# A change to a kernel

A Trainium2 kernel in raw Bass. Each change is traced through the code before it is run; then its result is given, and at the end why.

## The inputs

From the reference program:

~~~python
D_MODEL = 1024
BATCH = 1
SEQ = 512
DEPTH = 2
N_A_LAYERS = DEPTH // 2
N_B_LAYERS = DEPTH - N_A_LAYERS
LRU_WIDTH = D_MODEL
LRU_BLOCKS = 8
LRU_BLOCK_W = LRU_WIDTH // LRU_BLOCKS
CONV_W = 4
LRU_C = 8.0
N_HEADS = 8
HEAD_DIM = D_MODEL // N_HEADS // 2
V_DIM = 2 * HEAD_DIM
QK_WIDTH = N_HEADS * 2 * HEAD_DIM
V_WIDTH = N_HEADS * V_DIM
D_FF = 4 * D_MODEL
Q_BLOCK = 128
NORM_EPS = 1e-6
SUBLN_EPS = 1e-5
kernel_name = "hawk_yoco_diff_attention_trunk"
_drawn_inputs = setup_inputs
def setup_inputs(seed: int = 0) -> dict:
    key = jax.random.key(seed)
    ks = jax.random.split(key, 24)
    f32 = jnp.float32
    nA, nB = N_A_LAYERS, N_B_LAYERS
    res_scale = (2.0 * DEPTH) ** -0.5
    def nrm(k, shape, fan_in, extra=1.0):
        return jax.random.normal(k, shape, f32) * (fan_in ** -0.5) * extra
    def gain(k, shape):
        return 1.0 + 0.02 * jax.random.normal(k, shape, f32)
    a0 = jax.random.uniform(ks[0], (nA, LRU_WIDTH), f32, 0.9, 0.999)
    s0 = a0 ** (1.0 / LRU_C)
    a_lambda = jnp.log(s0) - jnp.log1p(-s0)
    return {
        "x": jax.random.normal(ks[1], (BATCH, SEQ, D_MODEL), f32),
        "a_norm": gain(ks[2], (nA, D_MODEL)),
        "a_w_in": nrm(ks[3], (nA, D_MODEL, 2 * LRU_WIDTH), D_MODEL),
        "a_b_in": 0.01 * jax.random.normal(ks[4], (nA, 2 * LRU_WIDTH), f32),
        "a_conv_w": nrm(ks[5], (nA, CONV_W, LRU_WIDTH), CONV_W),
        "a_conv_b": 0.01 * jax.random.normal(ks[6], (nA, LRU_WIDTH), f32),
        "a_gate_w": nrm(ks[7], (nA, 2, LRU_BLOCKS, LRU_BLOCK_W, LRU_BLOCK_W), LRU_BLOCK_W),
        "a_gate_b": 0.01 * jax.random.normal(ks[8], (nA, 2, LRU_WIDTH), f32),
        "a_lambda": a_lambda,
        "a_w_out": nrm(ks[9], (nA, LRU_WIDTH, D_MODEL), LRU_WIDTH, res_scale),
        "kv_norm": gain(ks[10], (D_MODEL,)),
        "w_kv": nrm(ks[11], (D_MODEL, QK_WIDTH + V_WIDTH), D_MODEL),
        "b_norm": gain(ks[12], (nB, D_MODEL)),
        "b_w_q": nrm(ks[13], (nB, D_MODEL, QK_WIDTH), D_MODEL),
        "b_lam": 0.1 * jax.random.normal(ks[14], (nB, 4, HEAD_DIM), f32),
        "b_subln": gain(ks[15], (nB, V_DIM)),
        "b_w_o": nrm(ks[16], (nB, V_WIDTH, D_MODEL), V_WIDTH, res_scale),
        "mlp_norm": gain(ks[17], (DEPTH, D_MODEL)),
        "mlp_w1": nrm(ks[18], (DEPTH, D_MODEL, D_FF), D_MODEL),
        "mlp_w2": nrm(ks[19], (DEPTH, D_FF, D_MODEL), D_FF, res_scale),
        "final_norm": gain(ks[20], (D_MODEL,)),
    }
def setup_inputs(seed=0):
    import zlib
    import numpy as np
    out = dict(_drawn_inputs(seed))
    spreads = {}
    factors = {'a_norm': 8.0,
     'a_b_in': 3.252,
     'a_conv_b': 3.303,
     'a_gate_b': 8.0,
     'kv_norm': 26.019,
     'b_norm': 25.632,
     'b_subln': 64.0,
     'mlp_norm': 10.268,
     'final_norm': 8.734,
     'b_lam': 4.408}
    for name, (base, spread) in spreads.items():
        noise = np.random.default_rng([zlib.crc32(name.encode()), seed]).standard_normal(out[name].shape)
        drawn = base * np.exp(spread * noise) if base else spread * noise
        out[name] = __import__('jax').numpy.asarray(drawn.astype(out[name].dtype))
    for name, factor in factors.items():
        out[name] = (out[name] * factor).astype(out[name].dtype)
    return out
~~~

## The kernel

This version passes the check below. Parts that the changes do not touch are left out, as marked.

~~~python
import math
from contextlib import ExitStack
import numpy as np
import concourse.bass as bass
from concourse import mybir
P = 128
D = 1024
S = 512
NCH = D // P
HEADS = 8
HEAD_DIM = D // HEADS // 2
V_DIM = 2 * HEAD_DIM
D_FF = 4 * D
GROUPS = D_FF // D
# ... lines 15 to 17 left out
QB = S // P
# ... lines 19 to 26 left out
IN_ORDER = ("x0", "x1", "x2", "x3", "x4", "y0", "x5", "y1", "x6", "y2", "x7", "y3", "y4", "y5", "y6", "y7")
XT = [IN_ORDER.index(f"x{m}") for m in range(NCH)]
YT = [IN_ORDER.index(f"y{m}") for m in range(NCH)]
T_OUT = len(IN_ORDER)
A11, A12, A22, S1, S2, S3, S4 = range(7)
NOP = 7
HALF = S // 2
PAIRS = NCH // 2
PRODUCTS = ((A11, 0, 0), (S1, 1, 1), (S2, 0, 1), (S4, 0, 1), (S3, 1, 1), (A12, 0, 0), (A22, 1, 0))
FRESH = (0, 1, 5)
FIRST_SUM = (0, 1, 2, 6)
NPROD = len(PRODUCTS)
BANKS_SUM = ((4, 5), (6, 7))
PER = NCH + 2 * NPROD
T_MLP0 = T_OUT + NCH
T_V = T_MLP0 + PER * GROUPS
T_QK = T_V + NCH
T_O = T_QK + 2 * HEADS
T_MLP1 = T_O + NCH
TILES = T_MLP1 + PER * GROUPS
R_PER = NCH + 2
R_MLP0 = T_MLP0
R_V = R_MLP0 + R_PER * GROUPS
R_MLP1 = R_V + T_MLP1 - T_V
B_MLP0 = T_MLP0
B_KV = B_MLP0 + NCH * GROUPS
B_V = B_KV + NCH
SHIFT = T_V - B_V
B_MLP1 = T_MLP1 - SHIFT
assert R_V == B_V
def up_tile(layer, g, m):
    return (T_MLP0, T_MLP1)[layer] + PER * g + m
def down_tile(layer, g, p):
    return up_tile(layer, g, NCH + p)
def up_bank(layer, g, m):
    return (B_MLP0, B_MLP1)[layer] + NCH * g + m
def ring_tile(t):
    for layer, (t0, r0) in enumerate(((T_MLP0, R_MLP0), (T_MLP1, R_MLP1))):
        if t0 <= t < t0 + PER * GROUPS:
            g, n = divmod(t - t0, PER)
            if n < NCH:
                return r0 + R_PER * g + n
            n = n - NCH - 2 * PRODUCTS.index((A12, 0, 0))
            return r0 + R_PER * g + NCH + n if n in (0, 1) else None
    return t if t < T_MLP0 else t - SHIFT
RING_TILES = [t for t in range(TILES) if ring_tile(t) is not None]
assert [ring_tile(t) for t in RING_TILES] == list(range(len(RING_TILES)))
HALVES = (slice(0, S), slice(S, D))
LOADS = ((0, 1, 2, 3, 4, 10, 5, 11, 12, 13, 6, 14, 7, 15, 8, 9),
         (0, 1, 10, 11, 12, 2, 13, 14, 3, 15, 4, 5, 6, 7, 8, 9))
KV_ORDER = (4, 5, 6, 7, 0, 1, 2, 3)
# ... lines 78 to 81 left out
O_KV = O_U0 + 3 * PAIRS * GROUPS
# ... lines 83 to 86 left out
def o_pair(layer, g, j):
    return (O_U0, O_U1)[layer] + 3 * (PAIRS * g + j)
N_A, N_M0, N_KV, N_M1 = range(4)
# ... lines 90 to 101 left out
RING = 4
WARM_UP = 2
RAWS = 2
OPEN = 3
OPEN_ATT = 4
def build(nc, x_t, weights, gate_weights, vectors, lam_vecs, final_gain, out):
# ... lines 108 to 112 left out
    with keep:
        def sb(name, shape, dt, stack=keep):
            return stack.enter_context(nc.sbuf_tensor(name, shape, dt))
        def sem(name):
            return keep.enter_context(nc.semaphore(name))
        x = sb("x", [P, NCH, S], F32)
        w_raw = sb("w_raw", [P, RAWS, TILE], F32)
# ... lines 120 to 124 left out
        h_hi = sb("h_hi", [P, NCH, S], F32R)
# ... lines 126 to 179 left out
        scale2 = sb("scale2", [P, QB], F32)
        row_sq = sb("row_sq", [P, 2, QB], F32)
        row_norm = sb("row_norm", [P, 5, QB], F32)
        ps = keep.enter_context(nc.psum_tensor("ps", [P, 8, S], F32))
# ... lines 184 to 189 left out
        wlo_done = sem("wlo_done")
        tile_done = sem("tile_done")
# ... lines 192 to 238 left out
        b_sum_done = sem("b_sum_done")
        scale_done = sem("scale_done")
        y_read = sem("y_read")
        turned = sem("turned")
        turned_read = sem("turned_read")
        gain_in = sem("gain_in")
        rows_mm = sem("rows_mm")
        row_squares = sem("row_squares")
# ... lines 247 to 250 left out
        gained = sem("gained")
        out_dve = sem("out_dve")
        out_act = sem("out_act")
        stored = sem("stored")
# ... lines 255 to 257 left out
        def col(name, n=0):
            c = COLS[name] + n
            return vec[:, c:c + 1]
# ... lines 261 to 269 left out
        SOURCES = (("b11", None), ("b11", "T1"), ("b11", "T2"), ("b22", None), ("b12", "T3"),
                   (None, None), ("b11", "T4"))
        SUMS = {"T1": 0, "T2": 2, "T3": 4, "T4": 6}
        def sums_done(layer, g, name, half):
            return 2 * 4 * (layer * GROUPS + g) + SUMS[name] + half + 1
        def quarter_loads(layer, g):
            return 16 * (layer * GROUPS + g + 1)
        def sums_read(layer, g, i):
            return NPROD * (layer * GROUPS + g) + i + 1
        block = keep.enter_context(nc.Block())
        @block.sync
        def _(sp):
            def load_half(t, n):
                ks = slice(n * TILE // 2, (n + 1) * TILE // 2)
                sp.dma_start(w_raw[:, t, ks], weights[t][:, ks]).then_inc(half_in[2 * t + n], 16)
            def load_x(m):
                sp.dma_start(x[:, m, :], x_t[m]).then_inc(x_in[m], 16)
# ... lines 287 to 292 left out
            for m in range(2, NCH):
                load_x(m)
            at_tile = 2
            def load_ring(r):
                nonlocal at_tile
                sp.wait_ge(wlo_done, RING_TILES[r - RAWS] + 1)
                sp.dma_start(w_raw[:, r % RAWS, :], weights[at_tile]).then_inc(raw_in[r % RAWS], 16)
                at_tile += 1
            def load_quarter(layer, g, q, half, last_product):
                nonlocal at_tile
                if g:
                    sp.wait_ge(wlo_done, down_tile(layer, g - 1, 2 * last_product + half) + 1)
                elif layer:
                    sp.wait_ge(tile_done, T_MLP1)
                else:
                    sp.wait_ge(olo_done, O_M0)
                sp.dma_start(QUARTERS[q][:, half, :], weights[at_tile]).then_inc(quarter_in[q][half], 16)
                at_tile += 1
            def load_group(layer, g):
                r0 = (R_MLP0, R_MLP1)[layer] + R_PER * g
                for n in LOADS[g > 0]:
                    if n < R_PER:
                        load_ring(r0 + n)
                    else:
                        which, half = divmod(n - R_PER, 2)
                        load_quarter(layer, g, ("b11", "b12", "b22")[which], half, (6, 4, 3)[which])
            for r in range(RAWS, R_MLP0):
                load_ring(r)
            for g in range(GROUPS):
                load_group(0, g)
            for r in range(R_V, R_MLP1):
                load_ring(r)
            for g in range(GROUPS):
# ... lines 326 to 340 stand in the diff
            own.step(nc.gpsimd.memset(ones[:, :], 1.0))
            own.step(nc.gpsimd.memset(three_halves[:, :], 1.5))
            own.step(nc.gpsimd.memset(eps_col[:, :], NORM_EPS))
# ... lines 344 to 348 left out
            for j in range(PAD):
                own.step(nc.gpsimd.tensor_scalar(pad[:, :, j:j + 1].rearrange("p m o -> p (m o)"), b_x, -1.0, 0.0, ALU.mult, ALU.add))
            own.step(nc.gpsimd.tensor_tensor(conv_c[:, :], taps[0], taps[1], ALU.add))
            for j in range(2, CONV_W):
                own.wait()
                own.step(nc.gpsimd.tensor_tensor(conv_c[:, :], conv_c[:, :], taps[j], ALU.add))
# ... lines 355 to 357 left out
            nc.gpsimd.tensor_tensor(conv_c[:, :], conv_c[:, :],
                                    vec[:, COLS["conv_b"]:COLS["conv_b"] + NCH],
                                    ALU.add).then_inc(conv_consts, 1)
            def accumulate(n, chunks=NCH):
                for m in range(chunks):
# ... lines 363 to 368 left out
                    else:
                        nc.gpsimd.tensor_tensor(acc[:, :], acc[:, :], work[:, m % 2, :],
                                                ALU.add).then_inc(acc_done, 1)
# ... lines 372 to 382 left out
            own.wait()
            nc.gpsimd.tensor_scalar(bias[:, :], bias[:, :], SLOPE_0, 0.0, ALU.mult,
                                    ALU.add).then_inc(consts_done, 1)
# ... lines 386 to 393 stand in the diff
        def _(act):
            own = Own(act, act_own)
            def split_hi(t):
# ... lines 397 to 399 left out
                act.wait_ge(raw_in[r % RAWS], 16 * (r // RAWS))
                if t >= RING:
                    act.wait_ge(tile_done, t - RING + 1)
                nc.scalar.activation(w_hi[:, t % RING, :], w_raw[:, r % RAWS, :],
                                     ACT.Copy).then_inc(whi_done, 1)
            def operand_hi(dst, m, gain):
                nc.scalar.activation(dst[:, m, :], x[:, m, :], ACT.Copy,
                                     scale=gain).then_inc(ohi_done, 1)
            def square(n, i, m):
                k = n * NCH + i
                if k >= NCH + 2:
                    act.wait_ge(acc_done, k - NCH - 1)
                nc.scalar.activation(work[:, i % 2, :], x[:, m, :], ACT.Square).then_inc(sq_done, 1)
# ... lines 413 to 464 left out
            def sigmoids(m):
# ... lines 466 to 469 left out
                nc.scalar.activation(lru_x[:, m, :], ps[:, bank_i, :], ACT.Sigmoid,
                                     bias=col("gate_b", NCH + m)).then_inc(gates_act, 1)
# ... lines 472 to 486 left out
            def gelu_of(m):
                act.wait_ge(bank_read, YT[m] + 1)
                nc.scalar.activation(gelu[:, m, :], gelu[:, m, :], ACT.Gelu_apprx_tanh,
                                     bias=col("b_in", NCH + m)).then_inc(gelu_done, 1)
# ... lines 491 to 570 left out
            def residual_step(t, b, n, gains):
                for m in range(NCH):
                    split_hi(t + m + RING)
                    act.wait_ge(bank_read, b + m + 1)
                    operand_hi(h_hi, m, col(gains[0], gains[1] + m))
                    square(n, m, m)
            residual_step(T_OUT, T_OUT, N_M0, ("mlp_norm", 0))
            def mlp_up(layer, g):
                for m in range(NCH):
# ... lines 580 to 585 stand in the diff
                    nc.scalar.activation(work[:, m % 2, :], ps[:, m % RING, :], ACT.Relu).then_inc(bank_read, 1)
                    act.wait_ge(bank_read, up_bank(layer, g, m) + 1)
                    if m > 1 or g:
                        act.wait_ge(olo_done, o_pair(layer, g, j - 1) + 2)
                    nc.scalar.activation(work[:, 2 + m % 2, :], work[:, m % 2, :],
                                         ACT.Square).then_inc(sq_u_done, 1)
                    act.wait_ge(sq_u_done, NCH * (layer * GROUPS + g) + m + 1)
                    if m % 2 == 0:
                        nc.scalar.activation(a_hi[:, j, A11, :], work[:, 2, 0:HALF],
                                             ACT.Copy).then_inc(ohi_done, 1)
                    else:
                        nc.scalar.activation(a_hi[:, j, A12:A22 + 1, :].rearrange("p o s -> p (o s)"),
# ... lines 598 to 604 stand in the diff
                        nc.scalar.activation(a_hi[:, j, S1:, :].rearrange("p o s -> p (o s)"),
                                             a_sum[:, :, :].rearrange("p o s -> p (o s)"),
                                             ACT.Copy).then_inc(ohi_done, 1)
                    if layer and g == 0 and 1 <= m <= 4:
                        for f in (2 * (m - 1), 2 * m - 1):
                            act.wait_ge(turned, NCH + f + 1)
                            tok, half = divmod(f, 2)
                            nc.scalar.activation(y[:, tok, HALVES[half]], ps[:, BANKS_TURN[f % 3], :],
                                                 ACT.Copy).then_inc(turned_read, 1)
            def product_hi(layer, g, p):
                t = down_tile(layer, g, p)
                i, half = divmod(p, 2)
                q, total = SOURCES[i]
                if q is None:
                    split_hi(t)
                    return
                if total is None:
                    act.wait_ge(quarter_in[q][half], quarter_loads(layer, g))
                else:
                    act.wait_ge(b_sum_done, sums_done(layer, g, total, half))
                act.wait_ge(tile_done, t - RING + 1)
                nc.scalar.activation(w_hi[:, t % RING, :], QUARTERS[q][:, half, :],
                                     ACT.Copy).then_inc(whi_done, 1)
            def mlp_down(layer, g, between=()):
                for p in range(2 * NPROD):
                    if p + RING < 2 * NPROD:
                        product_hi(layer, g, p + RING)
                    else:
                        split_hi(down_tile(layer, g, p + RING))
# ... lines 634 to 655 stand in the diff
                operand_hi(u_hi, m, col("b_norm", m))
                split_hi(T_V + m + RING)
                if m == 2:
                    norm_guess(N_KV)
# ... lines 660 to 745 left out
            def row_square(tok, half):
                nonlocal squares_of_rows
                n, squares_of_rows = squares_of_rows, squares_of_rows + 1
                if n >= 4:
                    act.wait_ge(row_squares, n - 3)
                nc.scalar.activation(work[:, n % 4, :], y[:, tok, HALVES[half]], ACT.Square,
                                     accum_out=row_sq[:, half, tok:tok + 1]).then_inc(row_squares, 1)
            def row_guess_of(tok):
                one = slice(tok, tok + 1)
                act.wait_ge(row_sum, tok + 1)
                nc.scalar.activation(row_norm[:, 1, one], row_norm[:, 0, one], ACT.Ln, scale=1.0 / D,
                                     bias=eps_col[:, 0:1]).then_inc(row_ln, 1)
                act.wait_ge(row_ln, tok + 1)
# ... lines 759 to 765 stand in the diff
            def rows_early(p):
                for i, toks, half in ((3, (0, 1), 1), (4, (2, 3), 1), (5, (0, 1), 0)):
                    if p == 2 * i + 2:
                        act.wait_ge(y_read, sums_read(1, GROUPS - 1, i))
                        for tok in toks:
                            row_square(tok, half)
                        if half == 0:
                            for tok in toks:
                                row_guess_of(tok)
# ... lines 775 to 786 stand in the diff
            def split_lo(t):
                if t >= TILES:
                    return
                r = ring_tile(t)
                dve.wait_ge(whi_done, t + 1)
                nc.vector.tensor_tensor(w_lo[:, t % RING, :], w_raw[:, r % RAWS, :],
                                        w_hi[:, t % RING, :], ALU.subtract).then_inc(wlo_done, 1)
# ... lines 794 to 811 left out
            def first_sum(m):
# ... lines 813 to 815 left out
                nc.vector.tensor_tensor(acc[:, :], work[:, 0, :] if m == 1 else acc[:, :],
                                        work[:, m % 4, :], ALU.add).then_inc(sum_done, 1)
# ... lines 818 to 843 left out
            def norm_newton(n):
# ... lines 845 to 851 left out
                if n in (N_M0, N_M1):
                    nc.vector.tensor_tensor(scale2[:, :], rstd_col[:, :], rstd_col[:, :],
                                            ALU.mult).then_inc(scale_done, 1)
# ... lines 855 to 883 left out
            def branch(m):
                t = XT[m]
                dve.wait_ge(tile_done, t + 1)
                nc.vector.tensor_tensor(pad[:, m, PAD:], ps[:, t % RING, :], rstd[:, :],
                                        ALU.mult).then_inc(bank_read, 1)
            def y_scaled(m):
                t = YT[m]
                dve.wait_ge(tile_done, t + 1)
# ... lines 892 to 1026 left out
            def residual_step(t, o0, gains):
                for m in range(NCH):
                    dve.wait_ge(tile_done, t + m + 1)
                    nc.vector.tensor_tensor(x[:, m, :], x[:, m, :], ps[:, (t + m) % RING, :],
                                            ALU.add).then_inc(bank_read, 1)
# ... lines 1032 to 1035 left out
            def pair_lo(layer, g, j, n):
                first, end, src = ((A11, A12, work[:, 2, 0:HALF]), (A12, S1, work[:, 3, :]),
                                   (S1, NOP, a_sum[:, :, :].rearrange("p o s -> p (o s)")))[n]
                dve.wait_ge(ohi_done, o_pair(layer, g, j) + n + 1)
                nc.vector.tensor_tensor(a_lo[:, j, first:end, :].rearrange("p o s -> p (o s)"), src,
                                        a_hi[:, j, first:end, :].rearrange("p o s -> p (o s)"),
                                        ALU.subtract).then_inc(olo_done, 1)
            def pair_sums(layer, g, j):
                even, odd = work[:, 2, :], work[:, 3, :]
                dve.wait_ge(sq_u_done, NCH * (layer * GROUPS + g) + 2 * j + 2)
# ... lines 1046 to 1054 left out
            def weight_sum(layer, g, name, half):
                dve.wait_ge(wlo_done, down_tile(layer, g, {"T1": 0, "T2": 2, "T4": 4}.get(name, 2) + half) + 1)
                if name == "T1":
                    dve.wait_ge(quarter_in["b12"][half], quarter_loads(layer, g))
                    out, a, b = b11, b12, b11[:, half, :]
                elif name == "T2":
                    dve.wait_ge(quarter_in["b22"][half], quarter_loads(layer, g))
                    dve.wait_ge(b_sum_done, sums_done(layer, g, "T1", half))
                    out, a, b = b11, b22, b11[:, half, :]
                elif name == "T3":
                    dve.wait_ge(b_sum_done, sums_done(layer, g, "T2", half))
                    out, a, b = b12, b22, b12[:, half, :]
                else:
                    r = ring_tile(down_tile(layer, g, 2 * 5 + half))
                    dve.wait_ge(raw_in[r % RAWS], 16 * (r // RAWS))
                    dve.wait_ge(b_sum_done, sums_done(layer, g, "T2", half))
                    nc.vector.tensor_tensor(b11[:, half, :], w_raw[:, r % RAWS, :], b11[:, half, :],
                                            ALU.subtract).then_inc(b_sum_done, 1)
                    return
                nc.vector.tensor_tensor(out[:, half, :], a[:, half, :], b, ALU.subtract).then_inc(b_sum_done, 1)
            def product_lo(layer, g, p):
                t = down_tile(layer, g, p)
                q, _ = SOURCES[p // 2]
                if q is None:
                    split_lo(t)
                    return
                dve.wait_ge(whi_done, t + 1)
                nc.vector.tensor_tensor(w_lo[:, t % RING, :], QUARTERS[q][:, p % 2, :],
                                        w_hi[:, t % RING, :], ALU.subtract).then_inc(wlo_done, 1)
            def mlp_up(layer, g):
                for m in range(NCH):
                    t, j = up_tile(layer, g, m), m // 2
                    if m <= RING:
# ... lines 1088 to 1093 stand in the diff
                        pair_lo(layer, g, j, 0)
                    else:
                        pair_sums(layer, g, j)
# ... lines 1097 to 1145 stand in the diff
                nc.vector.tensor_tensor(x[:, m, :], x[:, m, :], ps[:, i, :], ALU.add).then_inc(bank_read, 1)
# ... lines 1147 to 1168 stand in the diff
                    out=lam_tmp[:, :], in0=lam_in[:, 2 * k * HEAD_DIM:(2 * k + 1) * HEAD_DIM],
                    in1=lam_in[:, (2 * k + 1) * HEAD_DIM:(2 * k + 2) * HEAD_DIM], scale=1.0, scalar=0.0,
                    op0=ALU.mult, op1=ALU.add, accum_out=lam_s[:, k:k + 1]).then_inc(lam_prod, 1)
                dve.wait_ge(lam_prod, k + 1)
# ... lines 1173 to 1176 left out
            nc.vector.tensor_scalar(lam_s[:, 6:7], col("subln"), 1.0 - LAM_INIT, None,
# ... lines 1178 to 1181 left out
            for half in range(2):
# ... lines 1183 to 1188 left out
                dve.wait_ge(tile_done, T_V + 4 * half + 4)
# ... lines 1190 to 1193 left out
            def query(h):
                dve.wait_ge(tile_done, T_QK + 2 * h + 1)
# ... lines 1196 to 1198 left out
            def key(h):
                dve.wait_ge(tile_done, T_QK + 2 * h + 2)
# ... lines 1201 to 1218 left out
            def combined(h, j):
# ... lines 1220 to 1228 left out
                nc.vector.scalar_tensor_tensor(out=prob[:, s, 0, 0:n], in0=prob[:, s, 1, 0:n],
                                               scalar=ratio[:, s:s + 1], in1=prob[:, s, 0, 0:n],
                                               op0=ALU.mult, op1=ALU.add).then_inc(prob_done, 1)
            def variance(h):
                first = total[:, h % 2, :, 0:1].rearrange("p q o -> p (q o)")
# ... lines 1234 to 1238 left out
                nc.vector.scalar_tensor_tensor(
                    out=o_stats[:, h % 2, 1, :], in0=o_stats[:, h % 2, 0, :], scalar=1.0 / V_DIM,
                    in1=o_stats[:, h % 2, 3, :], op0=ALU.mult, op1=ALU.add).then_inc(var_done, 1)
            def sub_newton(h):
# ... lines 1243 to 1249 left out
                nc.vector.scalar_tensor_tensor(out=o_stats[:, h % 2, 4, :], in0=tmp, scalar=1.5, in1=g,
                                               op0=ALU.add, op1=ALU.mult).then_inc(sub_rstd, 1)
# ... lines 1252 to 1311 left out
            def row_sum_of(tok):
                one = slice(tok, tok + 1)
                dve.wait_ge(row_squares, (5, 6, 7, 8)[tok])
                nc.vector.tensor_tensor(row_norm[:, 0, one], row_sq[:, 0, one], row_sq[:, 1, one],
                                        ALU.add).then_inc(row_sum, 1)
                dve.wait_ge(row_sum, tok + 1)
                own.step(nc.vector.tensor_scalar(row_norm[:, 2, one], row_norm[:, 0, one], -0.5 / D,
                                                 -0.5 * NORM_EPS, ALU.mult, ALU.add))
            def row_newton(tok):
                one = slice(tok, tok + 1)
                guess = row_norm[:, 1, one]
                dve.wait_ge(row_guess, tok + 1)
                own.wait()
                own.step(nc.vector.scalar_tensor_tensor(out=row_norm[:, 3, one], in0=guess, scalar=guess,
                                                        in1=row_norm[:, 2, one], op0=ALU.mult, op1=ALU.mult))
                own.wait()
                nc.vector.scalar_tensor_tensor(out=row_norm[:, 4, one], in0=row_norm[:, 3, one], scalar=1.5,
                                               in1=guess, op0=ALU.add, op1=ALU.mult).then_inc(row_rstd, 1)
            def normed_rows(tok, cs):
                dve.wait_ge(row_rstd, tok + 1)
# ... lines 1332 to 1355 stand in the diff
                ws = slice(k * P, (k + 1) * P)
                pairs = ((w_hi, hi), (w_hi, lo), (w_lo, hi))
                for n in parts:
                    w, o = pairs[n]
                    ins = nc.tensor.matmul(ps[:, bank, :], w[:, slot, ws], o[:, k, :],
# ... lines 1361 to 1366 left out
            def tile(t, free, hi, lo, o=None):
# ... lines 1368 to 1372 left out
                ins.then_inc(tile_done, 1)
            def open_tiles(t0, n, hi, lo, o, lag=0):
                for step in range(NCH + lag):
                    for t in range(t0, t0 + n):
# ... lines 1377 to 1383 left out
                        if k == NCH - 1:
                            ins.then_inc(tile_done, 1)
# ... lines 1386 to 1410 left out
            for k in range(NCH):
                for t in range(2):
# ... lines 1413 to 1418 left out
                    if k == NCH - 1:
                        ins.then_inc(tile_done, 1)
            gates_after = {4: (0,), 5: (1, 2), 6: (3,), 7: (4,), 9: (5,), 10: (6,), 12: (7,)}
            for t in range(2, T_OUT):
# ... lines 1423 to 1429 left out
                ins.then_inc(tile_done, 1)
# ... lines 1431 to 1435 left out
            def mlp_up(layer, g):
                for m in range(NCH):
# ... lines 1438 to 1443 left out
                    ins.then_inc(tile_done, 1)
# ... lines 1445 to 1449 left out
            def turn_x(f):
# ... lines 1451 to 1453 left out
                if f >= 3:
                    pe.wait_ge(turned_read, f - 2)
# ... lines 1456 to 1473 left out
            def mlp_down(layer, g):
                for i, (op, _, _) in enumerate(PRODUCTS):
                    if (layer, g, i) == (0, GROUPS - 1, NPROD - 1):
                        pe.wait_ge(bank_read, B_KV)
                        pe.wait_ge(consts_done, 2)
                        pe.wait_ge(y_read, sums_read(layer, g, 4))
                        for n in range(4):
                            turn_y(n)
                    for half in range(2):
                        t = down_tile(layer, g, 2 * i + half)
                        pe.wait_ge(wlo_done, t + 1)
                        if half == 0:
                            if i >= 2:
                                pe.wait_ge(y_read, sums_read(layer, g, i - 2))
                            elif g:
                                pe.wait_ge(y_read, sums_read(layer, g - 1, (6, 5)[i]))
                            elif i == 1:
                                pe.wait_ge(scale_done, layer + 1)
                            if (layer, g, i) == (1, 0, 0):
                                pe.wait_ge(turned_read, 2 * QB)
                        last = (layer, g, i, half) == (1, GROUPS - 1, NPROD - 1, 1)
                        steps = [(jj, n) for n in range(2) for jj in range(2)] if last else [
                            (jj, n) for jj in range(2) for n in range(2)]
                        for jj, n in steps:
                            if i < 2 and n == 0:
                                pe.wait_ge(olo_done, o_pair(layer, g, 2 * half + jj) + (1, 3)[i])
                            ins = product_passes(BANKS_SUM[i % 2][n], t % RING, op, half, jj, n,
                                                 i in FRESH and half == 0 and jj == 0,
                                                 half == 1 and jj == 1, i not in FRESH)
                            if last and jj == 1:
                                ins.then_inc(rows_mm, 1)
                        if not last:
                            ins.then_inc(tile_done, 1)
# ... lines 1507 to 1509 left out
            for half in range(2):
                for s in range(4):
                    t = T_V + half * 4 + s
                    tile_starts(t, B_KV + 4)
                    if half == 1 and s == 0:
                        pe.wait_ge(bank_read, B_V)
                        pe.wait_ge(rstd_done, N_KV + 2)
                    for kk in range(2):
                        i = 2 * s + kk
                        k = KV_ORDER[i]
                        if half == 0:
                            pe.wait_ge(olo_done, O_KV + i + 1)
                        cs = slice(kk * S, (kk + 1) * S)
                        for tok in range(QB):
                            ts = slice(tok * P, (tok + 1) * P)
                            for n, (o, w) in enumerate(((h_hi, w_hi), (h_lo, w_hi), (h_hi, w_lo))):
# ... lines 1526 to 1532 stand in the diff
                    ins.then_inc(tile_done, 1)
                    if half == 0 and s == 2:
                        pe.wait_ge(bank_read, B_V)
                        stats(N_KV)
            def kq_part(h, part):
                which, quarter = divmod(part, 4)
                t = T_QK + 2 * h + which
                if quarter == 0:
                    tile_starts(t, t - 1 - SHIFT if h else B_V + 4)
                for k in (2 * quarter, 2 * quarter + 1):
                    if which == 0:
                        ins = passes(1, t % RING, u_hi, u_lo, k)
                    else:
                        ins = passes(0, t % RING, h_hi, h_lo, k)
                if quarter == 3:
                    ins.then_inc(tile_done, 1)
            def scores(h, j):
# ... lines 1550 to 1552 left out
                if j == 0:
                    pe.wait_ge(bank_read, T_QK - SHIFT + 2 * h + 2)
# ... lines 1555 to 1592 left out
            def output_part(t, chunks):
                for k in chunks:
# ... lines 1595 to 1600 left out
                    if k == HEADS - 1:
                        ins.then_inc(tile_done, 1)
# ... lines 1603 to 1605 left out
            pe.wait_ge(bank_read, T_QK - SHIFT)
# ... lines 1607 to 1674 left out
def kernel(**inputs):
# ... lines 1676 to 1683 left out
    def mlp(layer):
        for g in range(GROUPS):
            first = by_output(a["mlp_w1"][layer][:, g * D:(g + 1) * D])
# ... lines 1687 to 1692 left out
    first = by_output(a["a_w_in"][0])[[int(n[1]) + (NCH if n[0] == "y" else 0) for n in IN_ORDER]]
# ... lines 1694 to 1721 left out
~~~

## The check

Each version is built for the chip and then run in the instruction-level simulator with its race detector on. The run must end, and the outputs must be finite and agree with the reference within bounds. A version can fail by a data race, a semaphore race, a deadlock, NaN or inf, wrong values, a read of memory that it has not written, or a refusal by the build. The simulator fills memory that was never written with NaN and refuses most reads of bytes that still belong to an earlier tile.

## Change 1, to the kernel above

~~~diff
--- before.py
+++ after.py
@@ -326,15 +326,11 @@
                 load_group(1, g)
             sp.wait_ge(tile_done, up_tile(1, GROUPS - 1, NCH - 1) + 1)
             sp.dma_start(gain_rows[:, :], final_gain).then_inc(gain_in, 16)
-            for tok in range(2):
-                sp.wait_ge(out_dve, tok + 1)
-                sp.dma_start(out[tok], y[:, tok, :]).then_inc(stored, 16)
-            for tok in range(2, QB):
-                sp.wait_ge(out_act, tok - 1)
-                sp.dma_start(out[tok][:, HALVES[1]], y[:, tok, HALVES[1]]).then_inc(stored, 16)
-                sp.wait_ge(out_dve, tok + 1)
-                sp.dma_start(out[tok][:, HALVES[0]], y[:, tok, HALVES[0]]).then_inc(stored, 16)
-            sp.wait_ge(stored, 16 * (2 + 2 * 2))
+            for n, tok in enumerate((0, 2, 1, 3)):
+                for half, done in ((1, out_act), (0, out_dve)):
+                    sp.wait_ge(done, n + 1)
+                    sp.dma_start(out[tok][:, HALVES[half]], y[:, tok, HALVES[half]]).then_inc(stored, 16)
+            sp.wait_ge(stored, 16 * QB * 2)
         @block.gpsimd
         def _(pool):
             own = Own(pool, pool_own)
@@ -386,8 +382,8 @@
             accumulate(N_KV)
             accumulate(N_M1)
             pool.wait_ge(gain_in, 16)
-            pool.wait_ge(row_squares, 4)
-            for tok in range(2, QB):
+            for tok in range(QB):
+                pool.wait_ge(row_squares, tok + 1)
                 nc.gpsimd.tensor_tensor(y[:, tok, HALVES[1]], y[:, tok, HALVES[1]],
                                         gain_rows[:, HALVES[1]], ALU.mult).then_inc(gained, 1)
         @block.scalar
@@ -580,6 +576,8 @@
                     t, j = up_tile(layer, g, m), m // 2
                     if (g, m) == (0, 2):
                         norm_guess((N_M0, N_M1)[layer])
+                    if m == NCH - 1:
+                        product_hi(layer, g, m - RING)
                     act.wait_ge(tile_done, t + 1)
                     if (g, m) in ((0, 0), (0, 1)):
                         act.wait_ge(acc_done, (N_M0, N_M1)[layer] * NCH - 1 + m)
@@ -598,7 +596,7 @@
                                              work[:, 3, :], ACT.Copy).then_inc(ohi_done, 1)
                     if m < RING:
                         split_hi(t + RING)
-                    else:
+                    elif m < NCH - 1:
                         product_hi(layer, g, m - RING)
                     if m % 2:
                         act.wait_ge(a_sum_done, PAIRS * (layer * GROUPS + g) + j + 1)
@@ -634,22 +632,22 @@
                     for step in between:
                         step(p)
             def kv_operand(i):
-                m = KV_ORDER[i]
                 act.wait_ge(bank_read, B_KV + i + 1)
-                operand_hi(h_hi, m, col("kv_norm", m))
-                square(N_KV, i, m)
+                operand_hi(h_hi, KV_ORDER[i], col("kv_norm", KV_ORDER[i]))
             def kv_early(p):
                 if p == 11:
-                    for i in (0, 1):
+                    for i in range(4):
                         kv_operand(i)
                 elif p == 12:
-                    for i in (2, 3):
-                        kv_operand(i)
+                    for i in range(4):
+                        square(N_KV, i, KV_ORDER[i])
             for g in range(GROUPS):
                 mlp_up(0, g)
                 mlp_down(0, g, (kv_early,) if g == GROUPS - 1 else ())
             for i in range(4, NCH):
                 kv_operand(i)
+            for i in range(4, NCH):
+                square(N_KV, i, KV_ORDER[i])
             act.wait_ge(lam_prod, 2)
             nc.scalar.activation(lam_s[:, 2:4], lam_s[:, 0:2], ACT.Exp).then_inc(lam_exp, 1)
             for m in range(NCH):
@@ -759,7 +757,7 @@
                 nc.scalar.activation(row_norm[:, 1, one], row_norm[:, 1, one], ACT.Exp,
                                      scale=-0.5).then_inc(row_guess, 1)
             def scaled_rows(tok):
-                act.wait_ge(gained, tok - 1)
+                act.wait_ge(gained, tok + 1)
                 act.wait_ge(row_rstd, tok + 1)
                 nc.scalar.activation(y[:, tok, HALVES[1]], y[:, tok, HALVES[1]], ACT.Copy,
                                      scale=row_norm[:, 4, tok:tok + 1]).then_inc(out_act, 1)
@@ -775,12 +773,17 @@
             for g in range(GROUPS):
                 mlp_up(1, g)
                 mlp_down(1, g, (rows_early,) if g == GROUPS - 1 else ())
-            for tok in range(2, QB):
+            def last_square(tok):
                 act.wait_ge(y_read, sums_read(1, GROUPS - 1, NPROD - 1) + tok - 2)
                 row_square(tok, 0)
-                row_guess_of(tok)
-            for tok in range(2, QB):
-                scaled_rows(tok)
+            scaled_rows(0)
+            last_square(2)
+            row_guess_of(2)
+            last_square(3)
+            scaled_rows(2)
+            row_guess_of(3)
+            scaled_rows(1)
+            scaled_rows(3)
         @block.vector
         def _(dve):
             own = Own(dve, dve_own)
@@ -1088,6 +1091,10 @@
                         split_lo(t + RING - 1)
                     else:
                         product_lo(layer, g, m - RING - 1)
+                        weight_sum(layer, g, *(("T1", 0), ("T1", 1), ("T2", 0))[m - RING - 1])
+                    if m == NCH - 1:
+                        product_lo(layer, g, m - RING)
+                        weight_sum(layer, g, "T2", 1)
                     if m % 2 == 0:
                         if j:
                             pair_lo(layer, g, j - 1, 2)
@@ -1097,49 +1104,47 @@
                         pair_lo(layer, g, j, 1)
                     if (g, m) == (0, 2):
                         norm_newton((N_M0, N_M1)[layer])
-                    if m >= 5:
-                        weight_sum(layer, g, *(("T1", 0), ("T1", 1), ("T2", 0))[m - 5])
+                product_lo(layer, g, RING)
+                pair_lo(layer, g, PAIRS - 1, 2)
+            def add_bank(layer, g, i, n):
+                _, tokens, half = PRODUCTS[i]
+                tok = 2 * tokens + n
+                bank = ps[:, BANKS_SUM[i % 2][n], :]
+                to = y[:, tok, HALVES[half]]
+                if layer == 0 and g == 0 and i in FIRST_SUM:
+                    return nc.vector.tensor_scalar(to, bank, scale2[:, tok:tok + 1], None, ALU.mult)
+                return nc.vector.scalar_tensor_tensor(out=to, in0=bank, scalar=scale2[:, tok:tok + 1],
+                                                      in1=to, op0=ALU.mult, op1=ALU.add)
             def add_product(layer, g, i):
-                _, tokens, half = PRODUCTS[i]
-                first = layer == 0 and g == 0 and i in FIRST_SUM
-                final = layer == 1 and g == GROUPS - 1 and i == NPROD - 1
-                if not final:
-                    dve.wait_ge(tile_done, down_tile(layer, g, 2 * i + 1) + 1)
+                dve.wait_ge(tile_done, down_tile(layer, g, 2 * i + 1) + 1)
                 if i or g:
                     dve.wait_ge(y_read, sums_read(layer, g, i - 1))
-                for n in range(2):
-                    tok = 2 * tokens + n
-                    bank = ps[:, BANKS_SUM[i % 2][n], :]
-                    to = y[:, tok, HALVES[half]]
-                    if first:
-                        ins = nc.vector.tensor_scalar(to, bank, scale2[:, tok:tok + 1], None, ALU.mult)
-                    else:
-                        if final:
-                            dve.wait_ge(rows_mm, n + 1)
-                        ins = nc.vector.scalar_tensor_tensor(out=to, in0=bank, scalar=scale2[:, tok:tok + 1],
-                                                             in1=to, op0=ALU.mult, op1=ALU.add)
-                    if n or final:
-                        ins.then_inc(y_read, 1)
+                add_bank(layer, g, i, 0)
+                add_bank(layer, g, i, 1).then_inc(y_read, 1)
+            def add_rows(tok):
+                dve.wait_ge(rows_mm, tok - 1)
+                dve.wait_ge(y_read, sums_read(1, GROUPS - 1, NPROD - 2))
+                add_bank(1, GROUPS - 1, NPROD - 1, tok - 2).then_inc(y_read, 1)
             def mlp_down(layer, g, after=None):
-                for p in range(2 * NPROD):
-                    if p % 2:
-                        if (layer, g, p) == (1, 0, 1):
-                            dve.wait_ge(turned_read, 2 * QB)
-                        if (g, p) == (0, 1):
-                            dve.wait_ge(scale_done, layer + 1)
-                        if (layer, g, p) != (1, GROUPS - 1, 2 * NPROD - 1):
-                            add_product(layer, g, p // 2)
-                    if p + RING - 1 < 2 * NPROD:
-                        product_lo(layer, g, p + RING - 1)
-                    else:
-                        split_lo(down_tile(layer, g, p + RING - 1))
-                    if p == 0:
-                        pair_lo(layer, g, PAIRS - 1, 2)
-                    for at_p, name, half in ((0, "T2", 1), (1, "T3", 0), (2, "T3", 1), (3, "T4", 0), (4, "T4", 1)):
-                        if p == at_p:
-                            weight_sum(layer, g, name, half)
+                for i in range(NPROD):
+                    if i == 0 and (layer, g) == (1, 0):
+                        dve.wait_ge(turned_read, 2 * QB)
+                    if i == 0 and g == 0:
+                        dve.wait_ge(scale_done, layer + 1)
+                    if (layer, g, i) != (1, GROUPS - 1, NPROD - 1):
+                        add_product(layer, g, i)
+                    for p in ((2 * i + 4,) if i else ()) + (2 * i + 5,):
+                        if p < 2 * NPROD:
+                            product_lo(layer, g, p)
+                        elif i < NPROD - 2 or (i == NPROD - 2 and (p == 2 * NPROD or (layer, g) != (0, GROUPS - 1))):
+                            split_lo(down_tile(layer, g, p))
+                    for name, half in {0: (("T3", 0),), 1: (("T3", 1),), 2: (("T4", 0),), 3: (("T4", 1),)}.get(i, ()):
+                        weight_sum(layer, g, name, half)
                     if after is not None:
-                        after(p)
+                        after(i)
+                if (layer, g) == (0, GROUPS - 1):
+                    split_lo(down_tile(layer, g, 2 * NPROD + 1))
+                split_lo(down_tile(layer, g, 2 * NPROD + 2))
             def kv_chunk(i):
                 m = KV_ORDER[i]
                 dve.wait_ge(turned, i + 1)
@@ -1147,22 +1152,22 @@
             def kv_lo(i):
                 m = KV_ORDER[i]
                 operand_lo(h_lo, h_hi, m, col("kv_norm", m), O_KV + i)
-            def kv_early(p):
-                if p == 11:
-                    for i in range(4):
-                        kv_chunk(i)
-                        if i:
-                            kv_lo(i - 1)
-                elif p == 12:
-                    kv_lo(3)
+            def kv_early(i):
+                if i == NPROD - 2:
+                    for n in range(4):
+                        kv_chunk(n)
+                    for n in range(2):
+                        kv_lo(n)
+                elif i == NPROD - 1:
+                    for n in range(2, 4):
+                        kv_lo(n)
             for g in range(GROUPS):
                 mlp_up(0, g)
                 mlp_down(0, g, kv_early if g == GROUPS - 1 else None)
             for i in range(4, NCH):
                 kv_chunk(i)
-                if i > 4:
-                    kv_lo(i - 1)
-            kv_lo(NCH - 1)
+            for i in range(4, NCH):
+                kv_lo(i)
             dve.wait_ge(lam_loaded, 16)
             for k in range(2):
                 nc.vector.tensor_tensor_reduce(
@@ -1332,24 +1337,24 @@
                 nc.vector.scalar_tensor_tensor(out=y[:, tok, cs], in0=y[:, tok, cs],
                                                scalar=row_norm[:, 4, tok:tok + 1], in1=gain_rows[:, cs],
                                                op0=ALU.mult, op1=ALU.mult).then_inc(out_dve, 1)
-            def rows_early(p):
-                if p == 2 * NPROD - 2:
-                    dve.wait_ge(gain_in, 16)
-                    for tok in range(2):
-                        row_sum_of(tok)
-                    for tok in range(2):
-                        row_newton(tok)
-                    for tok in range(2):
-                        normed_rows(tok, slice(0, D))
             for g in range(GROUPS):
                 mlp_up(1, g)
-                mlp_down(1, g, rows_early if g == GROUPS - 1 else None)
-            add_product(1, GROUPS - 1, NPROD - 1)
-            for tok in range(2, QB):
+                mlp_down(1, g)
+            dve.wait_ge(gain_in, 16)
+            for tok in range(2):
                 row_sum_of(tok)
-            for tok in range(2, QB):
+            for tok in range(2):
                 row_newton(tok)
-                normed_rows(tok, HALVES[0])
+            normed_rows(0, HALVES[0])
+            add_rows(2)
+            add_rows(3)
+            row_sum_of(2)
+            row_newton(2)
+            normed_rows(2, HALVES[0])
+            row_sum_of(3)
+            normed_rows(1, HALVES[0])
+            row_newton(3)
+            normed_rows(3, HALVES[0])
         @block.tensor
         def _(pe):
             def passes(bank, slot, hi, lo, k, parts=(0, 1, 2)):
@@ -1526,7 +1531,7 @@
                                 ins = nc.tensor.matmul(ps[:, 4 * half + tok, :], o[:, k, ts], w[:, t % RING, cs],
                                                        start=(i == 0 and n == 0),
                                                        stop=(i == NCH - 1 and n == 2))
-                        if half == 0 and i == 0:
+                        if half == 0 and i == 1:
                             pe.wait_ge(y_read, sums_read(0, GROUPS - 1, NPROD - 1))
                             for n in range(4, NCH):
                                 turn_y(n)
~~~

### Trace

1. The hunks, in order.
 - SP: final stores reordered to tokens 0, 2, 1, 3, in halves, gated by `out_act`/`out_dve`.
 - Pool: gains all four rows (`gained`).
 - ACT `mlp_up`: `product_hi(3)` moves ahead of the m = 7 tile wait.
 - ACT kv: operands and squares are separated (`ohi_done`, `sq_done`, `work`).
 - ACT tail: `scaled_rows` waits `tok + 1`; new row order (`row_sq`, `row_norm`).
 - DVE `mlp_up`: `weight_sum` is placed beside `product_lo`; `product_lo(3)` at m = 7, then `product_lo(4)` and the last `pair_lo` after the loop.
 - DVE `mlp_down`: looped by product i, splits in pairs, T3/T4 moved (`b12`, `b11`, `w_raw`, `w_lo`, `wlo_done`).
 - DVE kv and final rows: reordered, `add_rows` on banks 4 and 5.
 - PE: `turn_y(4..7)` moves to i == 1.

2. Final stores. DVE issues `normed_rows` for 0, 2, 1, 3 and ACT issues `scaled_rows` for 0, 2, 1, 3. SP waits n + 1 for n = 0..3 on each, so each count names the right row. Eight stores give 128, and `16 * QB * 2` = 128.

3. Pool gain. `row_squares` counts half 1 of tokens 0, 1, 2, 3 as 1 to 4, so `tok + 1` follows the square that reads the same half. Half 1 of y belongs to products 1 to 4, and the squares wait on sums 3 and 4. That order is closed by `act.wait_ge(y_read, sums_read(1, GROUPS - 1, i))`.

4. Does the early `product_hi(3)` cause a cycle? Let T be the first up tile. Its tile is T+11, so it waits `tile_done` T+8 (up tile 7) and T1 half 1. DVE issues T1 half 1 at m = 6, after `product_lo(1)`, whose high part ACT made at m = 5. The T+8 wait is the value m = 7 was about to wait on anyway. DVE at m = 7 then runs `product_lo(2)`, T2 half 0, `product_lo(3)`, T2 half 1. Each in-place write of `b11` comes after the low part that read its old value, and `wlo_done` of tile 2 + half is waited. No cycle here.

5. `product_lo(4)` after the up loop waits `whi_done` T+13. ACT's `product_hi(4)` waits `tile_done` T+9, which is down tile 0. PE tile 0 needs only component 1 of pairs 0 and 1, produced long before. The delayed `pair_lo(3, 2)` is needed first by product 1, half 1 (`+ 3`), not by tile 0, so PE can proceed.

6. DVE `mlp_down` by hand, with the splits in each trip:
 - i = 0: p = 5, then T3 half 0.
 - i = 1: p = 6, 7, then T3 half 1.
 - i = 2: p = 8, 9, then T4 half 0.
 - i = 3: p = 10, 11, then T4 half 1.
 - i = 4: p = 12, 13.
 - i = 5: p = 14 and, except in the last group of layer 0, 15.
 - After the loop: 15 there, then 16.

 The sequence is 5, 6, ..., 16, so the count in `wlo_done` stays in tile order. The next `mlp_up` resumes with T'+3 for its new base T'.

7. Are the T sums right for the quarters? T3 overwrites `b12`, whose earlier use was T1; product 4 (p = 8, 9) takes it later. T4 overwrites `b11` after `product_lo(4)` and `product_lo(5)`, by the wait on tile 4 + half. ACT's `product_hi(12)` waits `b_sum_done` for T4. The values come out right so far.

8. T4 also reads the ring: `nc.vector.tensor_tensor(b11[:, half, :], w_raw[:, r % RAWS, :], ...)`, with r = `ring_tile(down_tile(layer, g, 10 + half))`, that is r0 + 8 + half. Who may overwrite that slot? SP in `load_ring(r)` waits only `sp.wait_ge(wlo_done, RING_TILES[r - RAWS] + 1)`. Slot r0+8 is refilled by r0+10 after low split p = 10, and slot r0+9 by r0+11 after low split p = 11.
 - Half 0: T4 is issued at i = 2 and split p = 10 at i = 3. ACT/DVE queues are strict FIFO, so the increment for p = 10 comes after the T4 read.
 - Half 1: at i = 3 the loop runs `product_lo(10)`, `product_lo(11)` first. Source of product 5 is `(None, None)`, so both go to `split_lo`, which ends `.then_inc(wlo_done, 1)`. Only then comes `weight_sum(..., "T4", 1)`, reading `w_raw[:, (r0+9) % 2, :]`.

9. Real numbers for group 0 of layer 0: R_MLP0 = T_MLP0 = 24, so r0 = 24 and r0+9 = 33, slot 1. The split of down tile 11 (tile 24 + 19 = 43) brings `wlo_done` to 44. Group 1 starts at r = 34; LOADS[1] begins 0, 1, so SP issues r = 34, then r = 35 with wait `RING_TILES[33] + 1` = 44, into slot 1. T4 half 1 has yet to read slot 1.

10. Does another wait close it? T4's waits are `wlo_done` for tile 5, `raw_in` for r = 33 and `b_sum_done` for T2; all order DVE behind earlier work. SP waits neither `b_sum_done` nor anything issued after T4 before r = 35. In the removed code T4 half 1 ran at p = 4, beside `product_lo(7)`, far ahead of split 11; that ordering is gone. The DMA's fixed latency, mostly completion cost in the Trainium skill's "DMA: Bandwidth & Descriptors", is timing rather than an order. The DMA write and the DVE read are therefore unordered, in every group that has a following ring load.

11. Remaining places.
 - kv: the four ACT operands at p = 11 wait `bank_read` from chunks DVE issues at i = 5, and `split_hi(15)` precedes them. `kv_lo(0)`, `kv_lo(1)` wait on these operands. No cycle.
 - PE `turn_y(4..7)` at i == 1 waits a `y_read` that DVE reaches at i = 6, after `kv_lo(1)`; `olo_done` O_KV+2 is therefore available.
 - Tail: ACT's `row_guess_of(0)` waits on DVE's `row_sum_of(0)` after `mlp_down`; DVE does not need ACT past p = 12 there. `last_square(2)` waits the count that `add_rows(2)` gives. `row_newton(3)` waits guess 4, after `scaled_rows(2)`, which needs only rstd 3. The chain advances.

12. Weighing: no deadlock appears in the printed lines, and numbers may even be right when the DMA lands late. The read of `w_raw` by T4 half 1 against the refill is unordered from group 0 on, independent of schedule, so the race detector should report a data race in the first MLP.

Verdict before the run: it fails with a data race (chance of passing: 5 in 100).

### Result

The version failed with a data race.

~~~text
RaceCondition: Single-core race (core 0)
WRITE(w_raw) without proper synchronization with prior op READ(w_raw) which is DVE instruction #245, but this WRITE is only synchronized with DVE instructions through #244. The current op is SDMA packets on HWDGE queue of SP (qSPDynamicHW) engines 0,1,2,3,4,5,6,7,8,9,10,11,12,13,14,15 (#51 on engine 0).
Prior Instruction I-3019 : DVE TensorTensor wait:S[b_sum_done]>=4 out=[dt.float32@b11_set+1024:[[2048, 128], [1, 1024]]] in=[dt.float32@w_raw_set+1024:[[2048, 128], [1, 1024]], dt.float32@b11_set+1024:[[2048, 128], [1, 1024]]] op=AluOpType.subtract  update:S[b_sum_done]++1
Current Instruction I-143 :  SP DMACopy wait:S[wlo_done]>=44 out=[dt.float32@w_raw_set+1024:[[2048, 128], [1, 1024]]] in=[dt.float32@weights_set+5373952:[[1024, 128], [1, 1024]]] queue=qSPDynamicHW mode=Copy oob_is_err=True cce_op=AluOpType.bypass single_packet=False ant_dge_precooked=True  update:S[raw_in1]+=16
~~~

## Trying a fix

Steps 8 to 10 found this. DVE #245 is T4 half 1, reading slot 1 of `w_raw`; SP's r = 35 refill waits only `wlo_done` >= 44, split p = 11, which is #244. T4 half 1 must therefore precede that split.

~~~diff
--- before.py
+++ after.py
@@ -1139,5 +1139,5 @@
                         elif i < NPROD - 2 or (i == NPROD - 2 and (p == 2 * NPROD or (layer, g) != (0, GROUPS - 1))):
                             split_lo(down_tile(layer, g, p))
-                    for name, half in {0: (("T3", 0),), 1: (("T3", 1),), 2: (("T4", 0),), 3: (("T4", 1),)}.get(i, ()):
+                    for name, half in {0: (("T3", 0),), 1: (("T3", 1),), 2: (("T4", 0), ("T4", 1))}.get(i, ()):
                         weight_sum(layer, g, name, half)
                     if after is not None:
~~~

T4 half 1 now precedes splits 10 and 11, so `wlo_done` >= 44 covers its read. The order of `b_sum_done` stays T3, T4; split 5 is already issued, and ring load r0+9 needs only the split of up tile 7, so no cycle appears. T3 half 1 still follows split 7, but SP's next load of `b22` half 1 comes after ring load 3, which waits a later split. A fault hidden in the kv or row tails remains the main risk. Chance of passing: 84 in 100.

The patched version passed the check.

The run confirms that T4 half 1 before split 11 cures the fault on the simulator; the patched version was not run on a chip. It gives up the change's place for T4 half 1 at i = 3: its `raw_in` wait now stands before split 10. Between splits 10 and 11 would also do. "needs only the split of up tile 7" is false: SP issues in order, so the waits of its earlier loads count too.

## Why change 1 failed

The deciding rule, from code and message, is that a refill must be ordered after the slot's last reader. Before the change T4 half 1 ran at p = 4, beside `product_lo(7)`, so the count that split 11 posts implied that the read was over.

A chip can be harmed: by the Trainium skill's pages on DMA and VectorE, HWDGE's first byte comes after about 0.6 µs, while an fp32 `tensor_tensor` over 1024 elements takes about 1.2 µs. Not run on a chip.

The trace in hindsight. The forecast before the first run was right, and by the true cause: steps 8 to 10 hold. Two side claims are false. Step 5 says that PE tile 0 "needs only component 1 of pairs 0 and 1"; it also waits `pe.wait_ge(wlo_done, t + 1)` and, in a later group, a `y_read` of the group before. DVE issues the work behind both before `product_lo(4)`, so no cycle follows. Step 11 says `scaled_rows(2)` "needs only rstd 3"; it also waits `act.wait_ge(gained, tok + 1)`, which is 3. Pool supplies that after `gain_in` and three squares, so the chain still advances. The pass of the patched version, which keeps the paired splits, the kv order and the tail, agrees with the closures in steps 2 to 7 and 11, in the simulator only. Half 0, closed in step 8 by DVE order, was not the reported pair.

To carry over. When a change moves a read of a ring slot later on its engine, find the semaphore value that releases the slot's refill and check that the increment reaching it still comes after every reader, not only after the one that posts it. A reader that it does not cover must be covered in another way, for example by another wait that the issuing engine makes before the refill, as T3 half 1 is before the load of `b22` half 1.
